# A change to a kernel

A Trainium2 kernel in raw Bass. Each change is traced through the code before it is run; then its result is given, and at the end why.

## The inputs

From the reference program:

~~~python
D_MODEL = 1024
BATCH = 1
SEQ = 512
DEPTH = 2
HEAD_DIM = 64
EPS = 1e-6
NEG_INF = -1e30
A_HEADS = 8
A_BRANCHES = ((128, 1), (512, 4), (2048, 16))
T5_BUCKETS = 32
T5_MAX_DIST = 1024
B_HEADS = 8
B_Q_RANK = 768
B_KV_RANK = 256
B_NOPE = 64
B_ROPE = 32
B_V = 64
ROPE_BASE = 10000.0
ATTN_BLOCK = 128
C_GROUPS = 8
C_GROUP_W = 64
C_CHUNK = 128
C_WIDTH = C_GROUPS * C_GROUP_W
D_HEADS = 8
GRID_W = 64
NA_ROWS = 8
NA_COLS = 16
FFN_HIDDEN = -(-8 * D_MODEL // (3 * 256)) * 256
A_WIDTH = A_HEADS * HEAD_DIM
D_WIDTH = D_HEADS * HEAD_DIM
EVEN_IN = 3 * A_WIDTH + B_Q_RANK + B_KV_RANK + B_ROPE
EVEN_MIX = A_WIDTH + B_HEADS * B_V
ODD_IN = 2 * C_WIDTH + 3 * D_WIDTH
ODD_MIX = C_WIDTH + D_WIDTH
N_EVEN = (DEPTH + 1) // 2
N_ODD = DEPTH // 2
DEPTH_2 = 1
HEAD_SIZE = 64
D_RWKV = D_MODEL
N_HEADS_RWKV = D_RWKV // HEAD_SIZE
DECAY_RANK = 64
AAA_RANK = 64
GATE_RANK = 128
VRES_RANK = 32
D_CONV = D_MODEL
CONV_WIDTH = 31
D_FF = 4 * D_MODEL
RMS_EPS = 1e-6
LN_EPS = 1e-5
DEPTH_3 = 1
def setup_inputs(seed=0):
    out = dict(first_inputs(seed))
    for name, value in second_inputs(seed + 1).items():
        if name != "x":
            out[name + "_2"] = value
    for name, value in third_inputs(seed + 2).items():
        if name != "x":
            out[name + "_3"] = value
    return out
def setup_inputs(seed=0):
    import zlib
    import numpy as np
    out = dict(_drawn_inputs(seed))
    spreads = {}
    factors = {'w_decay_up_2': 5.265,
     'k_k_2': 2.712,
     'gn_gain_2': 4.637,
     'gn_bias_2': 8.0,
     'conv_b_2': 8.0,
     'conv_ln_gain_2': 4.426,
     'conv_ln_bias_2': 8.0,
     'rel_bias_3': 6.65,
     'norm_mix_g_3': 3.576,
     'm_conv_w_3': 3.237,
     'm_conv_b_3': 200.0,
     'm_norm_g_3': 27.861,
     'da_lambda_3': 8.0,
     'da_norm_g_3': 25.915,
     'norm_ffn_g_3': 4.461,
     'ffn_conv_b_3': 4.79,
     'norm_ple_g_3': 200.0,
     'w_ple_gate_3': 28.744,
     'norm_final_g_3': 24.369,
     'p_3': 8.0,
     'w_ple_3': 8.0}
    for name, (base, spread) in spreads.items():
        noise = np.random.default_rng([zlib.crc32(name.encode()), seed]).standard_normal(out[name].shape)
        drawn = base * np.exp(spread * noise) if base else spread * noise
        out[name] = __import__('jax').numpy.asarray(drawn.astype(out[name].dtype))
    for name, factor in factors.items():
        out[name] = (out[name] * factor).astype(out[name].dtype)
    return out
~~~

## The kernel

This version passes the check below. Parts that the changes do not touch are left out, as marked.

~~~python
import math
from contextlib import ExitStack
import numpy as np
import concourse.bass as bass
from concourse import mybir
F32 = mybir.dt.float32
F32R = mybir.dt.float32r
ACT = mybir.ActivationFunctionType
ALU = mybir.AluOpType
AX = mybir.AxisListType.X
P = 128
S = 512
ST = S // P
D = 1024
DT = D // P
HD = 64
SLAB = 4096
# ... lines 18 to 25 left out
BAND = S + 3 * P
# ... lines 27 to 29 left out
    def __init__(self, nc, ctx, name, step=1, credit=8):
        self.sem = ctx.enter_context(nc.semaphore(name))
        self.step, self.credit = step, credit
        self.base = credit * step
    def done(self, n):
        return (n + 1) * self.step + self.base
    def freed(self, n, depth):
        return (n + 1 - depth) * self.step + self.base
    def advance(self, n):
        self.base += n * self.step
# ... lines 40 to 90 left out
SQ = dict(ident=0, ones=1, flip=2, headones=3)
# ... lines 92 to 103 left out
def build(nc, a, out, scratch, stop=None):
    top = ExitStack()
    with top:
        counts = []
        def sem(name, step=1, credit=8):
            counts.append(Count(nc, top, name, step, credit))
            return counts[-1]
        def sb(ctx, name, shape):
            return ctx.enter_context(nc.sbuf_tensor(name, shape, F32, allow_name_mangling=True))
        def sb_both(ctx, name, shape):
            with nc.sbuf_tensor(name + "_cut", shape, F32R, allow_name_mangling=True) as seen:
                pass
            return sb(ctx, name, shape), seen
# ... lines 117 to 122 left out
        dve_took = sem("dve_took")
        act_half = sem("act_half")
        dve_half = sem("dve_half")
        loaded = sem("loaded", 16)
# ... lines 127 to 132 left out
        stored = sem("stored", 16)
# ... lines 134 to 141 left out
        turned = sem("turned")
        staged = sem("staged")
        scored = sem("scored")
        maxed = sem("maxed")
        exped = sem("exped")
# ... lines 147 to 158 left out
        both_sq = sem("both_sq")
# ... lines 160 to 165 stand in the diff
                                          "centered", "sq", "sqsum", "var", "scaled", "silu", "xr", "lo_in", "partsum", "spilled", "wsig", "lo_act", "back")}
        rk = {n: sem("rk_" + n) for n in ("kk", "k2", "rks", "keysq", "keysum", "ss", "rn", "made", "spread", "bonsum", "bon", "ba", "ba_took",
# ... lines 168 to 171 left out
            def _(sp):
                for c in counts:
                    sp.sem_inc(c.sem, c.base)
        x = sb(top, "x", [P, DT, S])
        h, h_cut = sb_both(top, "h", [P, DT, S])
        h_hi_f, h_hi = sb_both(top, "h_hi", [P, DT, S])
        ring, ring_cut = sb_both(top, "ring", [P, 2, SLAB])
        ring_hi_f, ring_hi = sb_both(top, "ring_hi", [P, 2, SLAB])
        pool_words = ring_hi_f[:].rearrange("p s c -> p (s c)")
        work = sb(top, "work", [P, 4, S])
        sqsum, r_row = work[:, 2, :], work[:, 3, :]
# ... lines 183 to 189 left out
        ident, ones, headones = (squares[:, SQ[n], :] for n in ("ident", "ones", "headones"))
        bank = [top.enter_context(nc.psum_tensor(f"bank{i}", [P, S], F32)) for i in range(8)]
        def vec(name, k=0, n=1):
            return vecs[:, VOFF[name] + k:VOFF[name] + k + n] if isinstance(k, int) else vecs[:, bass.ds(k + VOFF[name], n)]
# ... lines 194 to 204 left out
        def plain(w, kt, c0, cols, k0=0):
            def load(sp, slot):
                return [sp.dma_start(slot[:, 0:kt * cols].rearrange("p (k c) -> p k c", k=kt),
                                     w[k0 * P:(k0 + kt) * P, c0:c0 + cols].rearrange("(k p) c -> p k c", p=P))]
            return load
        def listed(slabs):
            return projection(len(slabs), lambda sp, slot, j: slabs[j](sp, slot))
# ... lines 212 to 221 left out
        def run_ahead(sp, g, used, between=None):
# ... lines 223 to 230 left out
        def tail_on_act(act, n, gain, both=None):
# ... lines 232 to 244 left out
        def tail_on_pool(pool, both=None):
# ... lines 246 to 257 left out
        def root_on_act(act, eps_col=0):
            act.wait_ge(summed.sem, summed.done(0))
            act.activation(r_row, bank[7][:], ACT.Sqrt, bias=eps[:, eps_col:eps_col + 1], scale=1.0 / D)
            act.activation(r_col[:], bank[6][:, 0:ST], ACT.Sqrt, bias=eps[:, eps_col:eps_col + 1], scale=1.0 / D).then_inc(rooted.sem, 1)
        def sums_on_pe(pe, joined=False):
            if joined:
                pe.wait_ge(joined_sums.sem, joined_sums.done(0))
            nc.tensor.matmul(bank[7][:], ones, sqsum, start=True, stop=True)
            for t in range(ST):
                last = nc.tensor.matmul(bank[6][:, t:t + 1], sqsum[:, t * P:(t + 1) * P], ones[:, 0:1], start=True, stop=True)
            last.then_inc(summed.sem, 1)
# ... lines 269 to 275 stand in the diff
            nxt = plan[g["at"] + 1] if g["at"] + 1 < len(plan) and g.get("ahead", True) else None
# ... lines 277 to 282 left out
            tiles = tiles or (lambda j: [P] * 4)
            mode_of = mode if callable(mode) else (lambda j: mode)
            cum = [0]
# ... lines 286 to 302 left out
                return cols(j) if cols else (sum(tiles(j)) if mode_of(j) == "ch" else S)
# ... lines 304 to 401 left out
            def slab_halves():
                words = kts(0)[1] * width_of(0)
# ... lines 404 to 426 left out
            def cut_and_take(dve):
# ... lines 428 to 432 left out
                if join is not None:
                    dve.scalar_tensor_tensor(sqsum, join, EPS, sqsum, ALU.mult, ALU.add).then_inc(joined_sums.sem, 1)
                if fresh:
                    for q, part in enumerate(slab_halves()):
                        dve.wait_ge(rounded.sem, rounded.done(q))
                        last = dve.tensor_tensor(ring_cut[:, s0, part], ring[:, s0, part], ring_hi[:, s0, part].bitcast(F32), ALU.subtract)
                    last.then_inc(cut.sem, 1)
                cut_tiles(dve, 0)
                cut_slab(dve, 1)
# ... lines 442 to 448 stand in the diff
                        take(1, i)
# ... lines 450 to 513 left out
                def _(pe):
                    over_slabs(pe, pe_slab)
                if scalar or split:
                    @block.scalar
                    def _(act):
                        act_program(act)
                if split:
                    @block.vector
                    def _(dve):
                        cut_and_take(dve)
                elif vector:
                    @block.vector
                    def _(dve):
                        over_slabs(dve, lambda e, j, i=None: taker(e, takers[-1], j, i))
# ... lines 528 to 569 left out
                def _(pe):
                    for k in range(n):
                        pe.wait_ge(squared.sem, squared.done(k))
                        last = nc.tensor.matmul(bank[0][:], ones, sq[:, k, :], start=k == 0, stop=k == n - 1)
                    last.then_inc(summed.sem, 1)
# ... lines 575 to 592 left out
                    def _(pool):
                        tail_on_pool(pool)
# ... lines 595 to 600 left out
        def tok_to_ch(src, tiles, take, extra_act=None):
# ... lines 602 to 611 left out
                def _(dve):
                    for k in range(tiles):
                        dve.wait_ge(turned.sem, turned.done(k))
                        take(dve, k, bank[k % 4]).then_inc(dve_took.sem, 1)
# ... lines 616 to 619 left out
        def load_stage(*pairs):
            with nc.Block() as block:
                @block.sync
                def _(sp):
                    for dst, src in pairs:
                        sp.dma_start(dst, src).then_inc(loaded.sem, 16)
                    sp.wait_ge(loaded.sem, loaded.done(len(pairs) - 1))
            loaded.advance(len(pairs))
        def attention(pairs, rows, q_of, k_of, scale, v_of, vdim, store, band=None, k_pair=None, causal=False):
            U, AHEAD = 8, 2
# ... lines 630 to 633 left out
                negmax, den, recip = sb(ctx, "negmax", [P, 2]), sb(ctx, "den", [P, U]), sb(ctx, "recip", [P, U])
                sc_ps, pt_ps, o_ps = bank[0:2] + bank[6:8], bank[2:4], bank[4:6]
                scores_left = maxed if band is not None else exped
                def keys(u):
                    return (u // 2 + 1) * P if causal else S
# ... lines 639 to 742 left out
        w_ev, w_od, w2, w3 = a["ev_w_in"], a["od_w_in"], a["w_in_2"], a["w_in_3"]
# ... lines 744 to 749 left out
        def split_k(w, chunks, cols=1024):
# ... lines 751 to 780 left out
        g_lora = listed([lora_words])
        g_lora["dmas"] = 4
        g_out2 = split_k(a["w_out_2"], [8, 8])
# ... lines 784 to 791 stand in the diff
        g_out3 = listed([plain(a["w_out_3"], 8, c, 512) for c in (0, 512)])
# ... lines 793 to 800 left out
        htiles, hcut, hhi = ([b[:, k, :] for k in range(DT)] for b in (h, h_cut, h_hi))
        tab_a, tab_d, _, grid_rows, rows_m = scratch
        def spill(k):
            return bass.AP(tensor=tab_a.tensor, offset=k * P * (2 * S - 1) + 2 * S, ap=[[S, P], [1, S]])
        def toeplitz_rows(band, table, hd):
            return band[:, hd, :], bass.AP(tensor=table.tensor, offset=hd * P * (2 * S - 1), ap=[[1, P], [1, BAND]])
        lay0 = ExitStack()
        pool0, pool0_cut = sb_both(lay0, "pool0", [P, 8 * BAND])
        band_raw = pool0[:].rearrange("p (h j) -> p h j", h=8)
        mix, mix_cut = (b[:, 0:8 * S].rearrange("p (k s) -> p k s", k=8) for b in (pool0, pool0_cut))
        o_tok = pool0[:, 8 * S:12 * S].rearrange("p (t s) -> p t s", t=ST)
# ... lines 812 to 873 left out
                def _(act):
                    for k in range(DT):
                        if k == 0:
                            act.wait_ge(turned.sem, turned.done(DT + 3))
                        tail_on_act(act, k, gain0)
                @block.gpsimd
                def _(pool):
                    for c, v in enumerate((EPS, LN_EPS, GN_EPS, EPS * EPS)):
                        pool.memset(eps[:, c:c + 1], v)
                    pool.memset(rpb, 0.0).then_inc(consts_made.sem, 1)
                    tail_on_pool(pool)
# ... lines 885 to 894 left out
        def upright(band, heads, here, add=None, raw=None):
# ... lines 896 to 926 left out
                def _(act):
                    for c in range(1, n, 2):
                        to, ps = write(act, c)
                        act.activation(to, ps, ACT.Copy).then_inc(act_took.sem, 1)
# ... lines 931 to 938 left out
            def until(eng, name, n):
                eng.wait_ge(en[name].sem, en[name].done(n))
# ... lines 941 to 973 left out
                            last.then_inc(en["turned"].sem, 1)
# ... lines 975 to 1084 left out
                    def _(pool):
                        until(pool, "sq", 0)
                        for n in range(1, DT - 1):
                            until(pool, "sq", n)
                            pool.tensor_tensor(sqsum, sqsum, work[:, n % 2, :], ALU.add)
                            pool.drain().then_inc(en["sum"].sem, 1)
        def head_norm(t, factor):
            with ExitStack() as ctx:
                sq, ss = pool_words[:, 0:ST * S].rearrange("p (t s) -> p t s", t=ST), sb(ctx, "hn_ss", [P, ST * 4])
                with nc.Block() as block:
                    @block.scalar
                    def _(act):
                        act.activation(sq, t[:], ACT.Square).then_inc(squared.sem, 1)
                        act.wait_ge(dve_half.sem, dve_half.done(0))
                        act.activation(ss[:], ss[:], ACT.Sqrt, bias=eps[:, 0:1], scale=1.0 / P).then_inc(rooted.sem, 1)
                    @block.vector
                    def _(dve):
                        dve.wait_ge(squared.sem, squared.done(0))
                        dve.tensor_reduce(ss[:], sq.rearrange("p t (h c) -> p (t h) c", c=P), AX, ALU.add).then_inc(dve_half.sem, 1)
# ... lines 1104 to 1107 left out
                            v = t[:, n // 4, n % 4 * P:n % 4 * P + P]
                            dve.tensor_scalar(v, v, ss[:, n:n + 1], factor, ALU.mult, ALU.mult)
# ... lines 1110 to 1121 stand in the diff
                AHEAD = 2
# ... lines 1123 to 1131 stand in the diff
                    elif not last:
                        step(i + 1, u + by - ST)
                with nc.Block() as block:
# ... lines 1135 to 1144 stand in the diff
                            for t in range(u + 1):
                                last = nc.tensor.transpose(pt_ps[u % 2][:, t * P:(t + 1) * P], probs[:, u % 2, t * P:(t + 1) * P], ident)
# ... lines 1147 to 1154 left out
                        def head(i, last):
                            for u in range(ST):
                                ahead(score, i, u, last)
                                turn(i, u)
# ... lines 1159 to 1178 stand in the diff
                            b = u % 2
# ... lines 1180 to 1186 stand in the diff
                            c = slice(u, u + 1)
# ... lines 1188 to 1194 left out
                            dve.tensor_scalar(o_tok[:, u, bass.ds(i * MHD, MHD)], o_ps[u % 2][:, 0:MHD], absden[:, c], None, ALU.mult).then_inc(outdone.sem, 1)
                        def head(i, last):
# ... lines 1197 to 1210 stand in the diff
                        over_heads(dve, head)
                    @block.scalar
                    def _(act):
                        def expo(i, u):
                            b = u % 2
# ... lines 1216 to 1222 stand in the diff
                            act.activation(probs_t[:, u % 2, 0:keys(u)], pt_ps[u % 2][:, 0:keys(u)], ACT.Copy).then_inc(pcopied.sem, 1)
# ... lines 1224 to 1226 left out
                                ahead(expo, i, u, last)
# ... lines 1228 to 1236 stand in the diff
                def _(dve):
                    dve.tensor_copy(x[:, k, :], src)
        def rwkv(rkv, a_t, ld, gate):
# ... lines 1240 to 1243 left out
            def until(eng, name, t, n=None):
                if t >= 0:
                    eng.wait_ge(rk[name].sem, rk[name].done(t * per[name] + (per[name] - 1 if n is None else n)))
            with ExitStack() as ctx:
                flat, at = [pool_words, ring[:].rearrange("p s c -> p (s c)"), work[:].rearrange("p k s -> p (k s)")], [0, 0, 0]
                def tiles(n=1):
# ... lines 1250 to 1270 left out
                def tok(t):
# ... lines 1272 to 1525 left out
                            act.activation(e_m, l_of(t), ACT.Exp, scale=DECAY).then_inc(rk["made"].sem, 1)
# ... lines 1527 to 1631 left out
                    def _(sp):
                        for k in range(DT):
                            sp.dma_start(x[:, k, :], spill(k)).then_inc(mx["back"].sem, 16)
                        sp.wait_ge(mx["back"].sem, mx["back"].done(DT - 1))
# ... lines 1636 to 1640 left out
                def _(sp):
                    for j in range(2):
                        issue(sp, g_out2, j, (0, (g_out2["s0"] + j) % 2))
# ... lines 1644 to 1729 left out
            def until(eng, name, n):
                eng.wait_ge(mx[name].sem, mx[name].done(n))
# ... lines 1732 to 1829 left out
                        act.activation(h_hi[:, k, :], h[:, k, :], ACT.Identity, bias=mod[:, k:k + 1]).then_inc(mx["hi"].sem, 1)
# ... lines 1831 to 1891 left out
                                last.then_inc(mx["own"].sem, 1)
# ... lines 1893 to 1901 left out
                    dve.scalar_tensor_tensor(sum_both, sum_x, EPS, sum_fx, ALU.mult, ALU.add).then_inc(mx["both"].sem, 1)
# ... lines 1903 to 1920 left out
                                                     ALU.add, ALU.subtract).then_inc(mx["lo"].sem, 1)
# ... lines 1922 to 2002 left out
        def gated_ffn(g_gu, g_down, tail, with_modulation=False):
            with ExitStack() as ctx:
# ... lines 2005 to 2028 left out
                GU = 11
# ... lines 2030 to 2129 left out
                    def _(pool):
                        pool.memset(kpe[0:64, 0, :], 0.0)
# ... lines 2132 to 2144 left out
                    def _(pe):
                        for n in range(9):
                            src = q_b[:, n, :] if n < 8 else kpe[:, 0, :]
                            if n >= 2:
                                pe.wait_ge(dve_took.sem, dve_took.done(n - 2))
                            nc.tensor.matmul(bank[n % 2][0:96, :], swap, src, start=True, stop=True).then_inc(turned.sem, 1)
# ... lines 2151 to 2171 left out
        with ExitStack() as lay1:
# ... lines 2173 to 2183 left out
                    vector_tiles=lambda j: (0, 1, 2, 3) if j in (2, 3) else (), mode=lambda j: "ch" if j in (2, 3) else "tok", cols=lambda j: 512)
# ... lines 2185 to 2217 left out
                    def _(act):
                        act.wait_ge(dve_half.sem, dve_half.done(0))
                        act.activation(var[:], var[:], ACT.Sqrt, bias=eps[:, 0:1], scale=1.0 / S).then_inc(act_half.sem, 1)
# ... lines 2221 to 2256 left out
            attention(4, HD, lambda i, m: q_d[m * HD:m * HD + HD, i, :], None, HD ** -0.5,
                      lambda i, u, t: v_d[:, t, bass.ds((i * 2 + u % 2) * HD, HD)], HD,
                      lambda dve, i, u, ps, r: dve.tensor_scalar(o_tok[:, u // 2, bass.ds((i * 2 + u % 2) * HD, HD)], ps[:, 0:HD], r, None, ALU.mult),
                      band=lambda i, m: band[:, i * 2 + m, :], k_pair=lambda i: k_d[:, i, :])
# ... lines 2261 to 2266 left out
        with ExitStack() as blk2:
            with ExitStack() as lay2:
# ... lines 2269 to 2273 left out
                lo = work[:, 0:2, :]
# ... lines 2275 to 2282 left out
            s_one = sb(late, "s_one", [P, S])
            gain3 = lambda k: gain_23[:, k:k + 1]
            with ExitStack() as ctx:
# ... lines 2286 to 2294 left out
                project(g_ff_out, [hidden_cut[:, k, :] for k in range(FF2 // P)],
# ... lines 2296 to 2298 left out
                        tail=gain3, both=dict(one=s_one[:], gain=lambda k: vec("final2", k), tmp=(extra_f[:, 0, :], extra_f[:, 1, :])))
        MH, MD = 4, 128
        with ExitStack() as lay3:
            hm, hd_t = sb(lay3, "hm", [P, MH, S]), sb(lay3, "hd", [P, MH, S])
# ... lines 2303 to 2404 stand in the diff
                    band = pool_words[:, 0:4 * BAND].rearrange("p (h j) -> p h j", h=4)
                    o_tok = sb(ctx, "o_tok3", [P, ST, S])
# ... lines 2407 to 2414 stand in the diff
                            for n in range(2):
                                dve.tensor_tensor(prod[:, n:n + 1], lv[:, 2 * n:2 * n + 1], lv[:, 2 * n + 1:2 * n + 2], ALU.mult)
                            dve.drain().then_inc(dve_half.sem, 1)
                            dve.wait_ge(act_half.sem, act_half.done(0))
# ... lines 2419 to 2422 left out
                        def _(pe):
                            pe.wait_ge(dve_half.sem, dve_half.done(0))
                            nc.tensor.matmul(bank[0][:, 0:2], ones[0:64, :], prod[:], start=True, stop=True).then_inc(summed.sem, 1)
                        @block.scalar
                        def _(act):
                            act.wait_ge(summed.sem, summed.done(0))
                            act.activation(lam[:], bank[0][:, 0:2], ACT.Exp).then_inc(act_half.sem, 1)
# ... lines 2430 to 2432 left out
                    def subtract(dve, i, u, ps, r):
# ... lines 2434 to 2449 left out
                def _(pe):
                    nc.tensor.matmul(bank[7][:], ones, s_one[:], start=True, stop=True).then_inc(summed.sem, 1)
                @block.scalar
                def _(act):
                    for k in range(DT):
                        act.activation(h_hi[:, k, :], x[:, k, :], ACT.Copy, scale=gain3(k)).then_inc(tail_hi.sem, 1)
                    act.wait_ge(summed.sem, summed.done(0))
                    act.activation(s_one[:], bank[7][:], ACT.Sqrt, bias=eps[:, 0:1], scale=1.0 / D)
                @block.vector
                def _(dve):
                    for k in range(DT):
                        tail_on_dve(dve, k, gain3)
# ... lines 2462 to 2481 left out
        with ExitStack() as ctx:
            HT = FF1 // P
            hidden, hidden_cut = sb_both(ctx, "hidden3", [P, HT, S])
            hidden_hi = ctx.enter_context(nc.sbuf_tensor("hidden_hi", [P, 8, S], F32R, allow_name_mangling=True))
# ... lines 2486 to 2490 left out
                def _(pool):
                    pool.memset(prev[:, :, 0:2], 0.0)
# ... lines 2493 to 2524 left out
    vec = {"norm_mix0": f["norm_mix"][0], "norm_mix1": f["norm_mix"][1], "norm_ffn0": f["norm_ffn"][0], "norm_ffn1": f["norm_ffn"][1],
           "q_gain": f["ev_q_gain"], "kv_gain": f["ev_kv_gain"], "final1": f["final_gain"], "b_s": f["od_b_s"],
           "norm_mix_2": f["norm_mix_gain_2"], "norm_ffn_2": f["norm_ffn_gain_2"], "ada_b": f["ada_b_2"], "mu": f["mu_shift_2"],
           "w0": f["w0_2"], "a0": f["a0_2"], "k_k": f["k_k_2"], "k_a": f["k_a_2"], "r_k": f["r_k_2"], "gn_gain": f["gn_gain_2"],
           "gn_bias": f["gn_bias_2"], "conv_b": f["conv_b_2"], "ln_gain": f["conv_ln_gain_2"], "ln_bias": f["conv_ln_bias_2"],
           "final2": f["final_gain_2"], "conv_w": f["conv_w_2"], "c": f["c_2"], "norm_mix_3": f["norm_mix_g_3"],
# ... lines 2531 to 2548 left out
def program(nc, arrays, stop=None):
    views = {n: nc.dram_tensor("in_" + n, v.shape, mybir.dt.from_np(v.dtype), kind="ExternalInput").ap() for n, v in arrays.items()}
    out = nc.dram_tensor("out", (S, D), F32, kind="ExternalOutput").ap()
    scratch = [nc.dram_tensor(n, shape, F32, kind="Internal").ap()
# ... lines 2553 to 2563 left out
~~~

## The check

Each version is built for the chip and then run in the instruction-level simulator with its race detector on. The run must end, and the outputs must be finite and agree with the reference within bounds. A version can fail by a data race, a semaphore race, a deadlock, NaN or inf, wrong values, a read of memory that it has not written, or a refusal by the build. The simulator fills memory that was never written with NaN and refuses most reads of bytes that still belong to an earlier tile.

## Change 1, to the kernel above

~~~diff
--- before.py
+++ after.py
@@ -160,6 +160,8 @@
         both_sum = sem("both_sum")
         shaped = sem("shaped")
         joined_sums = sem("joined_sums")
+        mp = {n: sem("mp_" + n, 16 if n in ("words", "stored", "rows", "last_rows", "band") else 1) for n in
+              ("words", "hi", "lo", "made", "took", "pre", "log", "e4", "stored", "conv", "rows", "last_rows", "band", "bcol_t")}
         en = {n: sem("en_" + n) for n in ("turned", "p_t", "ple", "rounded", "cut", "stat", "root", "scaled", "sg", "sig", "xdone", "sq", "sum", "y", "col", "rcol",
                                           "out_act", "out_dve")}
         mx = {n: sem("mx_" + n, 16 if n in ("spilled", "back") else 1) for n in ("both", "stat", "root", "shaped", "hi", "lo", "rounded", "cut", "act", "dve", "glu", "prod", "added", "own", "zsum", "mean",
@@ -269,7 +271,7 @@
         def project(g, lo, hi=None, src=None, cut_here=(), scalar=None, vector=None, kts=None, group=1, tiles=None, mode="ch", cols=None,
                     looped=False, scalar_tiles=(0, 1, 2, 3), vector_tiles=(0, 1, 2, 3), outer=False, rms=False, tail=None, act_body=None,
                     pool_body=None, early=None, late_from=DT, sp_body=None, pe_body=None, pe_wait=None, dve_body=None, sp_last=None,
-                    act_tail=None, pool_tail=None, join=None, both=None):
+                    act_tail=None, pool_tail=None, join=None, both=None, dve_first=None, dve_second=None):
             split = hi is not None
             assert split == g["split"]
             n, s0 = g["n"], g["s0"]
@@ -442,7 +444,11 @@
                 cut_tiles(dve, 1)
                 if rms:
                     reciprocals(dve)
+                if dve_first:
+                    dve_first(dve)
                 take(0)
+                if dve_second:
+                    dve_second(dve)
                 if looped:
                     with dve.Fori(0, pairs) as i:
                         cut_slab(dve, 2, i)
@@ -784,8 +790,7 @@
         g_ff_in = projection(8, lambda sp, slot, j: [sp.dma_start(slot[:, :].rearrange("p (k c) -> p k c", k=DT),
                                                                   a["w_ff_in_2"][:, bass.ds(j * 512, 512)].rearrange("(k p) c -> p k c", p=P))])
         g_ff_out = listed([plain(a["w_ff_out_2"], 8, c0, 512, k0) for k0 in range(0, FF2 // P, 8) for c0 in (0, 512)])
-        g_in3 = listed([plain(w3, 8, c, 512) for c in (0, 512, 1024, 1536)] + [plain(w3, 8, 2048, 8)]
-                       + [plain(w3, 8, c, 512) for c in range(2056, 3592, 512)])
+        g_in3 = listed([plain(w3, 8, c, 512) for c in (0, 512, 1024, 1536, 2056, 2568, 3080)])
         g_gates3 = listed([plain(w3, 8, c, 512) for c in range(3592, 5640, 512)])
         g_brm = listed([plain(a["w_br_m_3"], 4, c, 512) for c in (0, 512)])
         g_brd = listed([plain(a["w_br_d_3"], 4, c, 512) for c in (0, 512)])
@@ -1110,12 +1115,10 @@
                 squared.advance(1)
                 dve_half.advance(1)
                 rooted.advance(1)
-        def mlstm(conv, rows, causal, bcol, mv, o_tok):
+        def mlstm(conv, rows, tri, bcol, cum, mv, o_tok, loads):
             MHD = 128
             with ExitStack() as ctx:
-                qs, ks = h_hi_f[:, 6, :], h_hi_f[:, 7, :]
-                masked, probs, probs_t = (h_hi_f[:, c:c + 2, :] for c in (0, 2, 4))
-                wexp = masked
+                wexp, probs, probs_t = (h_hi_f[:, c:c + 2, :] for c in (0, 2, 4))
                 negmax, den, floor = sb(ctx, "m_negmax", [P, 2]), sb(ctx, "m_den", [P, ST]), sb(ctx, "m_floor", [P, ST])
                 absden = sb(ctx, "m_absden", [P, ST])
                 sc_ps, pt_ps, o_ps = bank[0:2] + bank[6:8], bank[2:4], bank[4:6]
@@ -1123,9 +1126,8 @@
                 def keys(u):
                     return (u + 1) * P
                 def over_heads(eng, body):
-                    with eng.Fori(0, 3) as i:
-                        body(i, False)
-                    body(3, True)
+                    for i in range(4):
+                        body(i, i == 3)
                 def ahead(step, i, u, last, by=AHEAD):
                     if u + by < ST:
                         step(i, u + by)
@@ -1135,10 +1137,8 @@
                     @block.tensor
                     def _(pe):
                         def score(i, u):
-                            if u == 0:
-                                pe.wait_ge(staged.sem, staged.done(i))
                             pe.wait_ge(weighed.sem, weighed.freed(i * ST + u, 4))
-                            nc.tensor.matmul(sc_ps[u][:, 0:keys(u)], qs[:, u * P:(u + 1) * P], ks[:, 0:keys(u)], start=True, stop=True).then_inc(scored.sem, 1)
+                            nc.tensor.matmul(sc_ps[u][:, 0:keys(u)], conv[i][:, u * P:(u + 1) * P], conv[4 + i][:, 0:keys(u)], start=True, stop=True).then_inc(scored.sem, 1)
                         def turn(i, u):
                             pe.wait_ge(weighed.sem, weighed.done(i * ST + u))
                             pe.wait_ge(pcopied.sem, pcopied.freed(i * ST + u, 2))
@@ -1159,20 +1159,23 @@
                                 if u > 0:
                                     mix(i, u - 1)
                             mix(i, ST - 1)
+                        for t in range(ST):
+                            last = nc.tensor.transpose(bank[5][:, t * MH:(t + 1) * MH], cum[:, t * P:(t + 1) * P], ident[0:MH, 0:MH])
+                        last.then_inc(mp["bcol_t"].sem, 1)
                         for u in range(AHEAD):
                             score(0, u)
                         over_heads(pe, head)
                     @block.vector
                     def _(dve):
-                        def stage(i):
-                            dve.tensor_scalar(qs, conv[:, i, :], MHD ** -0.5, None, ALU.mult)
-                            dve.tensor_copy(ks, conv[:, i + 4, :]).then_inc(staged.sem, 1)
                         def peak(i, u):
-                            b, w0 = u % 2, (3 - u) * P
+                            b = u % 2
                             dve.wait_ge(exped.sem, exped.freed(i * ST + u, 2))
-                            dve.tensor_tensor(masked[:, b, 0:keys(u)], rows[:, i, u, 0:keys(u)], causal[:, w0:w0 + keys(u)], ALU.add)
+                            if i == 3 and u == 0:
+                                dve.wait_ge(mp["last_rows"].sem, mp["last_rows"].done(0))
+                            own = rows[i][u][:, u * P:(u + 1) * P]
+                            dve.tensor_tensor(own, own, tri[:], ALU.add)
                             dve.drain()
-                            dve.tensor_reduce(negmax[:, b:b + 1], masked[:, b, 0:keys(u)], AX, ALU.max, negate=True)
+                            dve.tensor_reduce(negmax[:, b:b + 1], rows[i][u], AX, ALU.max, negate=True)
                             dve.drain()
                             dve.tensor_tensor(floor[:, u:u + 1], negmax[:, b:b + 1], bcol[:, u, bass.ds(i, 1)], ALU.add).then_inc(maxed.sem, 1)
                         def weigh(i, u):
@@ -1180,7 +1183,7 @@
                             dve.wait_ge(scored.sem, scored.done(i * ST + u))
                             dve.wait_ge(exped.sem, exped.done(i * ST + u))
                             dve.wait_ge(pturned.sem, pturned.freed(i * ST + u, 2))
-                            dve.scalar_tensor_tensor(probs[:, b, 0:keys(u)], sc_ps[u][:, 0:keys(u)], 1.0, wexp[:, b, 0:keys(u)], ALU.mult, ALU.mult,
+                            dve.scalar_tensor_tensor(probs[:, b, 0:keys(u)], sc_ps[u][:, 0:keys(u)], MHD ** -0.5, wexp[:, b, 0:keys(u)], ALU.mult, ALU.mult,
                                                      accum_out=den[:, u:u + 1])
                             dve.drain().then_inc(weighed.sem, 1)
                         def finish(i, u):
@@ -1197,14 +1200,14 @@
                             for u in range(ST):
                                 if u >= 2:
                                     finish(i, u - 2)
-                                if u == ST - AHEAD and not last:
-                                    dve.wait_ge(scored.sem, scored.done(i * ST + ST - 1))
-                                    stage(i + 1)
                                 ahead(peak, i, u, last)
                                 ahead(weigh, i, u, last, by=1)
                             finish(i, ST - 2)
                             finish(i, ST - 1)
-                        stage(0)
+                        dve.wait_ge(mp["bcol_t"].sem, mp["bcol_t"].done(0))
+                        dve.tensor_scalar(bcol[:], bank[5][:, 0:ST * MH].rearrange("p (t h) -> p t h", t=ST), -1.0, None, ALU.mult)
+                        dve.wait_ge(mp["rows"].sem, mp["rows"].done(0))
+                        dve.drain()
                         for u in range(AHEAD):
                             peak(0, u)
                         weigh(0, 0)
@@ -1216,7 +1219,7 @@
                             act.wait_ge(maxed.sem, maxed.done(i * ST + u))
                             act.wait_ge(weighed.sem, weighed.freed(i * ST + u, 2))
                             act.activation(floor[:, u:u + 1], floor[:, u:u + 1], ACT.Exp)
-                            act.activation(wexp[:, b, 0:keys(u)], masked[:, b, 0:keys(u)], ACT.Exp, bias=negmax[:, b:b + 1]).then_inc(exped.sem, 1)
+                            act.activation(wexp[:, b, 0:keys(u)], rows[i][u], ACT.Exp, bias=negmax[:, b:b + 1]).then_inc(exped.sem, 1)
                         def copy(i, u):
                             act.wait_ge(pturned.sem, pturned.done(i * ST + u))
                             act.wait_ge(mixed.sem, mixed.freed(i * ST + u, 2))
@@ -1228,9 +1231,12 @@
                         for u in range(AHEAD):
                             expo(0, u)
                         over_heads(act, head)
+                    @block.sync
+                    def _(sp):
+                        loads(sp)
                 for c in (scored, maxed, exped, weighed, pturned, pcopied, mixed, outdone):
                     c.advance(4 * ST)
-                staged.advance(4)
+                mp["bcol_t"].advance(1)
         def copy_x(src, k):
             with nc.Block() as block:
                 @block.vector
@@ -2303,102 +2309,132 @@
             r_keep = sb(lay3, "r_keep", [P, S])
             with ExitStack() as mid:
                 dq, dk, dv = (sb(mid, n_, [P, 4, S]) for n_ in ("dq", "dk", "dv"))
-                o_tok = hd_t
                 with ExitStack() as ctx:
                     mv, mo = sb(ctx, "mv", [P, ST, S]), sb(ctx, "mo", [P, 4, S])
-                    b_if = sb(ctx, "b_if", [MH, 2])
-                    conv = h
+                    b_if, tri = sb(ctx, "b_if", [MH, 2]), sb(ctx, "tri", [P, P])
                     bcol = sb(ctx, "bcol", [P, ST, MH])
-                    cx = ctx.enter_context(ExitStack())
-                    pre_i, pre_f = (sb(cx, n_, [MH, S]) for n_ in ("pre_i", "pre_f"))
-                    tmp4, cum = h_hi_f[0:MH, 4, :], h_hi_f[0:MH, 5, :]
-                    qk = sb(cx, "qk", [P, 8, 3 + S])
+                    pre_i, pre_f = dv[0:MH, 0, :], sb(ctx, "pre_f", [MH, S])
+                    qk = sb(ctx, "qk", [P, 8, 3 + S])
+                    wg, wg_cut = sb_both(ctx, "w_if", [P, DT, 36])
+                    wg_hi = ctx.enter_context(nc.sbuf_tensor("w_if_hi", [P, DT, 36], F32R, allow_name_mangling=True))
+                    conv = [hm[:, k, :] for k in range(4)] + [hd_t[:, k, :] for k in range(4)]
+                    o_tok = qk[:, 0:ST, 0:S]
+                    e4, tmp4, cum = dq[0:MH, :, :], dk[0:MH, 0, :], pre_f
+                    wide = [(u + 1) * P for u in range(ST)]
+                    start = [sum(wide[:u]) for u in range(ST)]
+                    ROW = sum(wide)
+                    first_slot = (g_in3["s0"] + g_in3["n"]) % 2
+                    row_home = [pool_words[:, first_slot * SLAB + i * ROW:first_slot * SLAB + (i + 1) * ROW] for i in range(3)]
+                    row_home.append(pool_words[:, (1 - first_slot) * SLAB:(1 - first_slot) * SLAB + ROW])
+                    def until(eng, name, n):
+                        eng.wait_ge(mp[name].sem, mp[name].done(n))
                     with nc.Block() as block:
                         @block.gpsimd
                         def _(pool):
                             pool.memset(qk[:, :, 0:3], 0.0)
-                    load_stage((b_if[:], a["b_if_t"]))
+                            pool.memset(wg[:], 0.0)
+                    load_stage((b_if[:], a["b_if_t"]), (tri[:], a["c_causal_band"][:, 3 * P:4 * P]),
+                               *((wg[:, :, c:c + MH], w3[:, 2048 + n * MH:2048 + (n + 1) * MH].rearrange("(k p) c -> p k c", p=P)) for n, c in enumerate((0, 32))))
                     def scale3(dve, j, m, ps, n, s):
                         if j < 2:
                             return dve.tensor_tensor(qk[:, j * 4 + m, 3:], ps[:], r_row, ALU.mult)
                         if j == 3:
                             return dve.tensor_tensor(mo[:, m, :], ps[:], r_row, ALU.mult)
-                        if j == 4:
-                            return dve.tensor_tensor((pre_i, pre_f)[m][:], ps[0:MH, :], r_row[0:MH, :], ALU.mult)
-                        return dve.tensor_tensor((dq, dk)[j - 5][:, m, :], ps[:], r_row, ALU.mult)
+                        return dve.tensor_tensor((dq, dk)[j - 4][:, m, :], ps[:], r_row, ALU.mult)
                     def keep3(act, j, m, ps, n, s):
                         return act.activation((mv if j == 2 else dv)[:, m, :], ps[:], ACT.Copy, scale=r_col[:, m:m + 1])
-                    project(g_in3, hcut, hhi, rms=True, join=s_one[:], scalar=keep3, scalar_tiles=lambda j: (0, 1, 2, 3) if j in (2, 7) else (),
-                            vector=scale3, vector_tiles=lambda j: () if j in (2, 7) else (0, 1, 2, 3), tiles=lambda j: [4, 4] if j == 4 else [P] * 4,
-                            mode=lambda j: "tok" if j in (2, 7) else "ch", cols=lambda j: 8 if j == 4 else 512)
-                    if True:
-                        e4 = h_hi_f[0:MH, 0:ST, :]
-                        with nc.Block() as block:
-                            @block.vector
-                            def _(dve):
-                                dve.tensor_copy(r_keep[:], r_row)
-                                dve.wait_ge(act_half.sem, act_half.done(0))
-                                dve.tensor_scalar(pre_f[:], pre_f[:], 0.0, None, ALU.min)
+                    def prepare_on_act(act, j):
+                        if j == 0:
+                            act.activation(wg_hi[:], wg[:], ACT.Copy).then_inc(mp["hi"].sem, 1)
+                        if j == 1:
+                            until(act, "took", 0)
+                            act.activation(pre_i, pre_i, ACT.Identity, bias=b_if[:, 0:1]).then_inc(mp["pre"].sem, 1)
+                            act.activation(pre_f[:], pre_f[:], ACT.Identity, bias=b_if[:, 1:2])
+                            act.drain()
+                            act.activation(tmp4, pre_f[:], ACT.Abs)
+                            act.drain()
+                            act.activation(tmp4, tmp4, ACT.Exp, scale=-1.0)
+                            act.drain()
+                            act.activation(tmp4, tmp4, ACT.Ln, bias=ones[0:MH, 0:1]).then_inc(mp["log"].sem, 1)
+                        if j == 5:
+                            act.wait_ge(dve_took.sem, dve_took.done(11))
+                            act.activation(mo[:], mo[:], ACT.Sigmoid)
+                        if j == 6:
+                            for k in range(8):
+                                until(act, "conv", k)
+                                act.activation(conv[k], conv[k], ACT.Silu)
+                    def gate_products(pe, j):
+                        if j == 1:
+                            until(pe, "lo", 0)
+                            for k in range(DT):
+                                for n, (w, v) in enumerate(((wg_hi, hhi[k]), (wg_hi, hcut[k]), (wg_cut, hhi[k]))):
+                                    last = nc.tensor.matmul(bank[5][0:36, :], w[:, k, :], v, start=k == 0 and n == 0, stop=k == DT - 1 and n == 2)
+                            last.then_inc(mp["made"].sem, 1)
+                    def gate_taken(pe, j, m):
+                        if j == 1 and m == 1:
+                            until(pe, "took", 0)
+                    def cut_gates(dve):
+                        until(dve, "hi", 0)
+                        dve.tensor_tensor(wg_cut[:], wg[:], wg_hi[:].bitcast(F32), ALU.subtract).then_inc(mp["lo"].sem, 1)
+                    def take_gates(dve):
+                        until(dve, "made", 0)
+                        dve.tensor_tensor(pre_i, bank[5][0:MH, :], r_row[0:MH, :], ALU.mult)
+                        dve.tensor_tensor(pre_f[:], bank[5][32:32 + MH, :], r_row[32:32 + MH, :], ALU.mult).then_inc(mp["took"].sem, 1)
+                    def prepare_on_dve(dve, j):
+                        if j == 2:
+                            until(dve, "log", 0)
+                            dve.tensor_scalar(pre_f[:], pre_f[:], 0.0, None, ALU.min)
+                            dve.drain()
+                            dve.tensor_tensor(pre_f[:], pre_f[:], tmp4, ALU.subtract)
+                            dve.drain()
+                            dve.memset(tmp4, 1.0)
+                            dve.drain()
+                            for t in range(ST):
+                                c = slice(t * P, (t + 1) * P)
+                                dve.tensor_tensor_scan(cum[:, c], tmp4[:, c], pre_f[:, c], 0.0, ALU.mult, ALU.add)
+                            dve.drain()
+                            for t in range(ST):
+                                dve.tensor_tensor(e4[:, t, :], pre_i, cum[:], ALU.subtract)
+                            for t in range(1, ST):
                                 dve.drain()
-                                dve.tensor_tensor(pre_f[:], pre_f[:], tmp4, ALU.subtract)
-                                dve.drain()
-                                dve.memset(tmp4, 1.0)
-                                dve.drain()
-                                for t in range(ST):
-                                    c = slice(t * P, (t + 1) * P)
-                                    dve.tensor_tensor_scan(cum[:, c], tmp4[:, c], pre_f[:, c], 0.0, ALU.mult, ALU.add)
-                                dve.drain().then_inc(dve_half.sem, 1)
-                                for t in range(ST):
-                                    dve.tensor_tensor(e4[:, t, :], pre_i[:], cum, ALU.subtract)
-                                for t in range(1, ST):
-                                    dve.drain()
-                                    dve.tensor_scalar(e4[:, t, 0:t * P], e4[:, t - 1, 0:t * P], cum[:, t * P - 1:t * P], None, ALU.add)
-                                dve.drain().then_inc(dve_half.sem, 1)
-                                for k in range(8):
-                                    dve.tensor_scalar(conv[:, k, :], qk[:, k, 0:S], vec("m_conv_w", k), vec("m_conv_b", k), ALU.mult, ALU.add)
-                                for t in range(1, 4):
-                                    dve.drain()
-                                    for k in range(8):
-                                        last = dve.scalar_tensor_tensor(conv[:, k, :], qk[:, k, t:t + S], vec("m_conv_w", t * 8 + k), conv[:, k, :], ALU.mult, ALU.add)
-                                last.then_inc(dve_half.sem, 1)
-                                dve.wait_ge(turned.sem, turned.done(0))
-                                dve.tensor_scalar(bcol[:], bank[0][:, 0:ST * MH].rearrange("p (t h) -> p t h", t=ST), -1.0, None, ALU.mult)
-                            @block.scalar
-                            def _(act):
-                                act.activation(pre_i[:], pre_i[:], ACT.Identity, bias=b_if[:, 0:1])
-                                act.activation(pre_f[:], pre_f[:], ACT.Identity, bias=b_if[:, 1:2])
-                                act.drain()
-                                act.activation(tmp4, pre_f[:], ACT.Abs)
-                                act.drain()
-                                act.activation(tmp4, tmp4, ACT.Exp, scale=-1.0)
-                                act.drain()
-                                act.activation(tmp4, tmp4, ACT.Ln, bias=ones[0:MH, 0:1])
-                                act.drain().then_inc(act_half.sem, 1)
-                                act.activation(mo[:], mo[:], ACT.Sigmoid)
-                                act.wait_ge(dve_half.sem, dve_half.done(2))
-                                act.activation(conv[:], conv[:], ACT.Silu)
-                            @block.tensor
-                            def _(pe):
-                                pe.wait_ge(dve_half.sem, dve_half.done(0))
-                                for t in range(ST):
-                                    last = nc.tensor.transpose(bank[0][:, t * MH:(t + 1) * MH], cum[:, t * P:(t + 1) * P], ident[0:MH, 0:MH])
-                                last.then_inc(turned.sem, 1)
-                            @block.sync
-                            def _(sp):
-                                sp.wait_ge(dve_half.sem, dve_half.done(1))
-                                sp.dma_start(rows_m, e4).then_inc(stored.sem, 16)
-                                sp.wait_ge(stored.sem, stored.done(0))
-                        act_half.advance(1)
-                        dve_half.advance(3)
-                        turned.advance(1)
-                        stored.advance(1)
-                    cx.close()
-                    with ExitStack() as cx:
-                        rows = pool_words.rearrange("p (h t s) -> p h t s", h=MH, t=ST)
-                        causal = sb(cx, "causal", [P, BAND])
-                        load_stage((causal[:], a["c_causal_band"]),
-                                   (pool_words, bass.AP(tensor=rows_m.tensor, offset=0, ap=[[0, P], [1, MH * ST * S]])))
-                        mlstm(conv, rows, causal, bcol, mv, o_tok)
+                                dve.tensor_scalar(e4[:, t, 0:t * P], e4[:, t - 1, 0:t * P], cum[:, t * P - 1:t * P], None, ALU.add)
+                            dve.drain().then_inc(mp["e4"].sem, 1)
+                        else:
+                            t = j - 3
+                            for k in range(8):
+                                if t == 0:
+                                    last = dve.tensor_scalar(conv[k], qk[:, k, 0:S], vec("m_conv_w", k), vec("m_conv_b", k), ALU.mult, ALU.add)
+                                else:
+                                    last = dve.scalar_tensor_tensor(conv[k], qk[:, k, t:t + S], vec("m_conv_w", t * 8 + k), conv[k], ALU.mult, ALU.add)
+                                if t == 3:
+                                    last.then_inc(mp["conv"].sem, 1)
+                            dve.drain()
+                        if j == 4:
+                            until(dve, "stored", ST - 1)
+                        if j == 6:
+                            dve.tensor_copy(r_keep[:], r_row)
+                    def store_rows(sp, j):
+                        if j == 4:
+                            until(sp, "e4", 0)
+                            for u in range(ST):
+                                sp.dma_start(bass.AP(tensor=rows_m.tensor, offset=start[u], ap=[[ROW, MH], [1, wide[u]]]), e4[:, u, 0:wide[u]]).then_inc(mp["stored"].sem, 16)
+                    def rows_back(sp):
+                        until(sp, "stored", ST - 1)
+                        sp.dma_start(pool_words[:, first_slot * SLAB:first_slot * SLAB + 3 * ROW],
+                                     bass.AP(tensor=rows_m.tensor, offset=0, ap=[[0, P], [1, 3 * ROW]])).then_inc(mp["rows"].sem, 16)
+                    project(g_in3, hcut, hhi, rms=True, join=s_one[:], scalar=keep3, scalar_tiles=lambda j: (0, 1, 2, 3) if j in (2, 6) else (),
+                            vector=scale3, vector_tiles=lambda j: () if j in (2, 6) else (0, 1, 2, 3),
+                            mode=lambda j: "tok" if j in (2, 6) else "ch", act_body=prepare_on_act, pe_body=gate_products, pe_wait=gate_taken,
+                            dve_first=cut_gates, dve_second=take_gates, dve_body=prepare_on_dve, sp_body=store_rows, sp_last=rows_back)
+                    def last_loads(sp):
+                        sp.dma_start(row_home[3], bass.AP(tensor=rows_m.tensor, offset=3 * ROW, ap=[[0, P], [1, ROW]])).then_inc(mp["last_rows"].sem, 16)
+                        for hd in range(4):
+                            sp.dma_start(*toeplitz_rows(band_raw, tab_d, hd)).then_inc(mp["band"].sem, 16)
+                        until(sp, "band", 3)
+                    band_raw = h[:].rearrange("p k s -> p (k s)")[:, 0:4 * BAND].rearrange("p (h j) -> p h j", h=4)
+                    mlstm(conv, [[row_home[i][:, start[u]:start[u] + wide[u]] for u in range(ST)] for i in range(MH)], tri, bcol, cum, mv, o_tok, last_loads)
+                    for name, n in dict(hi=1, lo=1, made=1, took=1, pre=1, log=1, e4=1, stored=ST, conv=8, rows=1, last_rows=1).items():
+                        mp[name].advance(n)
                     head_norm(o_tok, 1.0)
                     tok_to_ch(o_tok, 4, lambda dve, k, ps: dve.scalar_tensor_tensor(hm[:, k, :], ps[:], vec("m_norm", k), mo[:, k, :], ALU.mult, ALU.mult))
                 with ExitStack() as ctx:
@@ -2407,8 +2443,9 @@
                     lv, prod, lam = sb(ctx, "lv", [64, 4]), sb(ctx, "prod", [64, 2]), sb(ctx, "lam", [P, 2])
                     first = sb(ctx, "first_map", [P, P])
                     r2 = sb(ctx, "r2", [P, 1])
-                    load_stage((lv[:], a["da_lambda_t"]), *(toeplitz_rows(band, tab_d, hd) for hd in range(4)))
-                    upright(band, 4, loaded)
+                    load_stage((lv[:], a["da_lambda_t"]))
+                    mp["band"].advance(4)
+                    upright(band, 4, mp["band"], raw=band_raw)
                     with nc.Block() as block:
                         @block.vector
                         def _(dve):
~~~

### Trace

1. Hunks in order.
   - New `mp` counts, 16-step for `words`, `stored`, `rows`, `last_rows`, `band`.
   - `project` gains `dve_first` and `dve_second`, placed around `take(0)`.
   - `g_in3` drops its 8-column slab: 8 slabs become 7.
   - `mlstm` takes `conv`, `rows` as lists, plus `tri`, `cum` and `loads`. `qs`/`ks` staging and `masked` go, heads are unrolled, `bcol` is made inside through bank 5, and a sync program is added.
   - The lay3 part moves gate preparation into `project` (bank 5, `wg`, and `dq`/`dk`/`dv` as scratch), packs the rows in DRAM, and moves `o_tok` to `qk`.
   - Band loads move to `h`; `upright` gets `mp["band"]` and `raw`.

2. Gate weights. `pool.memset(wg[:], 0.0)` fills all 36 columns in one block; `load_stage` then fills columns 0:4 and 32:36. Can any column be unwritten when `act.activation(wg_hi[:], wg[:], ACT.Copy)` reads it? No, 4:32 hold zeros. `cut_gates` waits `hi`, then subtracts into `wg_cut`, the same bytes as `wg`, element for element, in the form the ring slabs use. PE waits `lo`, which follows `hi`, so both operands exist. The 24 matmuls (8 k × 3) start once and stop once on `bank[5][0:36, :]`; 512 fp32 is one bank.

3. Partition 32. `dve.tensor_tensor(pre_f[:], bank[5][32:32 + MH, :], r_row[32:32 + MH, :], ALU.mult)` has inputs at 32 and output at 0. One input is PSUM and one is SBUF, so the Trainium skill's limit of one PSUM tensor input on VectorE (PSUM) holds, and its quadrant hang needs two SBUF inputs (VectorE page). `r_row` comes from a matmul with `ones` over all partitions, so rows 32:36 hold the same values as rows 0:4. Legal and right.

4. Bank 5 inside `project`. `sums_on_pe` uses banks 6 and 7. The bank choice for slab tiles is left out; `if j == 1 and m == 1: until(pe, "took", 0)` fits slab 1 using banks 4 to 7. Is there a cycle? DVE runs `cut_gates`, `take(0)`, `take_gates`; the last waits `made`. PE's `made` needs `lo`, earlier on DVE, and slab 0 finished. `took` then frees PE tile 1 and ACT's j==1 body. The visible DVE order has `cut_slab(dve, 1)` before `take(0)`, so slab 1 is cut already. No printed line closes a cycle. Where `pe_body` stands relative to the tiles is left out.

5. ACT chain. After `took`, `pre_i` and `pre_f` get their biases, a drain follows, then Abs, Exp and Ln with drains, and Ln increments `log`. Nothing waits on `pre`; does DVE see a finished `pre_i`? It waits `log`, which comes after drains behind the `pre_i` write. Closed. `mp["pre"]` is only advanced, matching one increment.

6. DVE body j=2. min, drain, subtract, drain, `memset(tmp4, 1.0)`, drain, scan. `cum` is `pre_f`, so the scan is in place. Each element is read at the position where it is written, and the next element's input is still untouched. Four chunks of 128 keep initial 0.0, as before. Then `e4[:, t, :] = pre_i - cum`, and for t=1..3 a drain followed by `e4[:, t, 0:t*P]` from t−1. At t=3, columns 0:384 come from the updated t=2, whose columns 256:384 are its own chunk. Right.

7. Borrowed storage. `e4` is `dq[0:4]`, rewritten by take 4. `store_rows` at SP j=4 waits `e4` and issues 4 DMAs; DVE body 4 waits `stored` done(3), all 64 increments, so no partial count passes. In `store_rows` SP waits only for `e4`, from DVE j=2, so no loop appears there. That body 4 stands before `take(4)` is in left-out lines. `tmp4` is `dk`, rewritten by take 5 on DVE after its own last use. `pre_i` is `dv`, rewritten by ACT at j=6, after PE slab 6, which needs DVE's cut of slab 6, later than body 2. Closed.

8. Convolution. Bodies j=3..6 give t=0..3; `qk` columns 0:3 are zeroed and the rest is written by takes 0 and 1. A drain follows the loop over k in each body. t=3 increments `conv` eight times, and ACT's Silu waits `done(k)`. Sigmoid of `mo` waits `dve_took.done(11)`: slabs 0, 1 and 3 make 12 vector tiles, slab 2 none. The index is right.

9. Row packing. wide = 128, 256, 384, 512; start = 0, 128, 384, 768; ROW = 1280. Three rows take 3840 of 4096 words in `first_slot`. With n=7 that slot, (s0+7)%2, was slab 5's. Does `rows_back` overwrite `ring_hi` while PE still reads slab 5? `sp_last` comes after the slab loads; the wait for slab 5's release lies in left-out lines. Head 3 goes to the other slot only in the next block. The DRAM write of head h at h·1280 + start matches the read at offsets 0 and 3840; 5120 words fit the former 4·4·512. `rows_back` waits `stored` in full, so the DRAM read is ordered.

10. `mlstm` start. PE transposes `cum` into bank 5 columns 0:16; DVE waits `bcol_t`, negates into `bcol`, waits `rows`, drains. `o_ps[1]` is bank 5 as well: PE's mix for u=1 needs `weighed`, incremented on a DVE drain after the `bcol` read. No collision. `peak` adds `tri` to the diagonal block only; old `causal` at (3−u)·128 + u·128 = 384, and `tri` is columns 384:512. Earlier columns are wholly visible keys, later ones are not read.

11. In-place rows. `own` is written, drained, reduced, drained, then `maxed`; ACT reads `rows[i][u]` after `maxed`. Each (i,u) is masked once. Head 3 is entered first at `peak(3, 0)`, from i=2, u=2, which waits `last_rows`. Scores drop the q scaling and `weigh` multiplies by `MHD ** -0.5`, so `den` and probs are unchanged. The unstaged `conv[i]` and `conv[4 + i]` are finished a block earlier, so removing the `staged` waits and the advance together leaves nothing waiting.

12. Band. `band_raw` is `h`, 3584 of 4096 words; `mlstm` uses only `h_hi_f` chunks 0 to 5. Does losing `h_cut` hurt the gates projection? The old code overwrote `h` too (`conv = h`), and the later block rebuilds `h_hi` and calls `tail_on_dve`. SP waits `band` done(3), and `advance(4)` precedes `upright`, so the count stands where `loaded` stood after `load_stage`. `upright`'s body is left out; it accepts `raw` already.

13. `o_tok` in `qk`, stride 515: the convolution is over, `head_norm` indexes `t[:]` and slices, `sq` is separate, and `qk` lives until `ctx` ends. All 11 names in the advance dictionary match their increments; `bcol_t` and `band` are advanced elsewhere. Space at the projection: minus 2048 for `pre_i`, plus 512 and 2×1152, about 768 bytes; small.

14. Weighing. No printed line gives a fault. The riskiest new access is the reuse of `dq[0:4]` as `e4`, closed by `until(dve, "stored", ST - 1)`; next is `rows_back` into slab 5's `ring_hi`, whose guard is not printed. A race there would be the likeliest failure. The forecast is a pass.

Verdict before the run: it passes the check (chance of passing: 76 in 100).

### Result

The version passed the check. It also gave the right result on a Trainium2 chip.

## Why change 1 passed

A near version failed with a semaphore race:

~~~text
SemaphoreRace: DVE (I-21904) waits for semaphore $157 mp_rows >= 144, which can be met by SP (I-20783) (incremented it to 144) and also by SP (I-22326) (incremented it to 160): on hardware the wait may pass after either.
~~~

From that version to this one:

~~~diff
--- before.py
+++ after.py
@@ -161,6 +161,6 @@
         shaped = sem("shaped")
         joined_sums = sem("joined_sums")
-        mp = {n: sem("mp_" + n, 16 if n in ("words", "stored", "rows", "band") else 1) for n in
-              ("words", "hi", "lo", "made", "took", "pre", "log", "e4", "stored", "conv", "rows", "band", "bcol_t")}
+        mp = {n: sem("mp_" + n, 16 if n in ("words", "stored", "rows", "last_rows", "band") else 1) for n in
+              ("words", "hi", "lo", "made", "took", "pre", "log", "e4", "stored", "conv", "rows", "last_rows", "band", "bcol_t")}
         en = {n: sem("en_" + n) for n in ("turned", "p_t", "ple", "rounded", "cut", "stat", "root", "scaled", "sg", "sig", "xdone", "sq", "sum", "y", "col", "rcol",
                                           "out_act", "out_dve")}
@@ -1172,5 +1172,5 @@
                             dve.wait_ge(exped.sem, exped.freed(i * ST + u, 2))
                             if i == 3 and u == 0:
-                                dve.wait_ge(mp["rows"].sem, mp["rows"].done(1))
+                                dve.wait_ge(mp["last_rows"].sem, mp["last_rows"].done(0))
                             own = rows[i][u][:, u * P:(u + 1) * P]
                             dve.tensor_tensor(own, own, tri[:], ALU.add)
@@ -2428,5 +2428,5 @@
                             dve_first=cut_gates, dve_second=take_gates, dve_body=prepare_on_dve, sp_body=store_rows, sp_last=rows_back)
                     def last_loads(sp):
-                        sp.dma_start(row_home[3], bass.AP(tensor=rows_m.tensor, offset=3 * ROW, ap=[[0, P], [1, ROW]])).then_inc(mp["rows"].sem, 16)
+                        sp.dma_start(row_home[3], bass.AP(tensor=rows_m.tensor, offset=3 * ROW, ap=[[0, P], [1, ROW]])).then_inc(mp["last_rows"].sem, 16)
                         for hd in range(4):
                             sp.dma_start(*toeplitz_rows(band_raw, tab_d, hd)).then_inc(mp["band"].sem, 16)
@@ -2434,5 +2434,5 @@
                     band_raw = h[:].rearrange("p k s -> p (k s)")[:, 0:4 * BAND].rearrange("p (h j) -> p h j", h=4)
                     mlstm(conv, [[row_home[i][:, start[u]:start[u] + wide[u]] for u in range(ST)] for i in range(MH)], tri, bcol, cum, mv, o_tok, last_loads)
-                    for name, n in dict(hi=1, lo=1, made=1, took=1, pre=1, log=1, e4=1, stored=ST, conv=8, rows=2).items():
+                    for name, n in dict(hi=1, lo=1, made=1, took=1, pre=1, log=1, e4=1, stored=ST, conv=8, rows=1, last_rows=1).items():
                         mp[name].advance(n)
                     head_norm(o_tok, 1.0)
~~~

The easiest break is the return of the packed rows. Two broadcast DMAs from SP fill them: heads 0 to 2 in `rows_back`, head 3 in `last_loads` one block later. `mlstm` waits for them separately, `mp["rows"].done(0)` before `peak(0, u)` and `mp["last_rows"].done(0)` at `i == 3 and u == 0`. No printed line between the two issues makes SP wait for the first.

In the near version both incremented `mp_rows`. Its base is 8 × 16 = 128, so `done(0)` is 144 and `done(1)` is 160. The message names the 144 wait on DVE and two increments that can meet it, I-20783 (to 144) and I-22326 (to 160); these are likely the first and the last load.

The message shows the checker's rule at work: an increment that a wait did not count, but that could also meet it, must be ordered after that wait or after the increments that the wait counted, and here the later load's increment is ordered after neither. The Trainium skill's DMA page gives the chip's reason: a DMA's 16 increments arrive engine by engine, so with two in flight on one semaphore the later one's early increments can complete the count before the earlier data has landed. The near version on a chip: not run.

Here `last_rows` has its own 16-step semaphore and its own advance of 1. The four `stored` DMAs and the four `band` DMAs each share one, but the printed waits on them ask for `done(3)`, the whole total.

The trace in hindsight. The forecast was right. Steps 10 and 11 decided the row path: they found the wait on `rows` and the wait on `last_rows`. They did not ask why two semaphores are needed, and step 14 ranked the `e4` reuse of `dq` first, so the near version's risk was closed without being named. Step 7 did note for `stored` that "no partial count passes", the same idea.



Steps 4, 7, 9 and 12 rested partly on left-out lines: the place of `pe_body`, body 4 before `take(4)`, slab 5's release before `rows_back`, and the body of `upright`. The simulator's pass settles those for its run with the race detector; the separate chip run gave the right result.

To carry over. When a load is split into two DMAs with separate waits, check that they do not share one semaphore unless the first is waited for before the second is issued; a shared count is sound when the only wait is for the total.
